# A change to a kernel

A Trainium2 kernel in Tile. Each change is traced through the code before it is run; then its result is given, and at the end why.

## The inputs

From the reference program:

~~~python
D_MODEL = 1024
BATCH = 1
SEQ = 2048
DEPTH = 1
MIX_WIDTH = D_MODEL
HG_WIDTH = MIX_WIDTH // 2
HG_HEAD_DIM = 128
HG_HEADS = HG_WIDTH // HG_HEAD_DIM
HG_EXPAND = 128
HG_FDIM = HG_HEADS * HG_EXPAND
HG_CHUNK = 64
ATT_WIDTH = MIX_WIDTH - HG_WIDTH
ATT_HEAD_DIM = 64
ATT_HEADS = ATT_WIDTH // ATT_HEAD_DIM
DILATED_PAIRS = ((128, 1), (512, 4), (2048, 16))
ATT_BLOCK = 128
D_FF = ((8 * D_MODEL + 3 * 256 - 1) // (3 * 256)) * 256
RMS_EPS = 1e-6
IN_SIZES = (HG_FDIM, HG_FDIM, HG_WIDTH, HG_WIDTH, ATT_WIDTH, ATT_WIDTH, ATT_WIDTH)
IN_WIDTH = HG_FDIM * 2 + HG_WIDTH * 2 + ATT_WIDTH * 3
kernel_name = 'hybrid_hgrn2_dilated_attn_adaln_block'
_first_inputs = setup_inputs
_narrow_inputs = setup_inputs
_drawn_inputs = setup_inputs
def setup_inputs(seed: int = 0) -> dict:
    key = jax.random.key(seed)
    ks = jax.random.split(key, 14)
    def nrm(k, shape, scale):
        return jax.random.normal(k, shape, jnp.float32) * scale
    return {
        'x': nrm(ks[0], (BATCH, SEQ, D_MODEL), 1.0),
        'c': nrm(ks[1], (BATCH, D_MODEL), 1.0),
        'w_ada': nrm(ks[2], (DEPTH, D_MODEL, 6 * D_MODEL), D_MODEL ** -0.5),
        'b_ada': nrm(ks[3], (DEPTH, 6 * D_MODEL), 0.01),
        'norm1_g': 1.0 + nrm(ks[4], (DEPTH, D_MODEL), 0.01),
        'w_in': nrm(ks[5], (DEPTH, D_MODEL, IN_WIDTH), D_MODEL ** -0.5),
        'hg_lb_logits': nrm(ks[6], (DEPTH + 1, HG_FDIM), 0.1),
        'hg_onorm_g': 1.0 + nrm(ks[7], (DEPTH, HG_HEAD_DIM), 0.01),
        'att_onorm_g': 1.0 + nrm(ks[8], (DEPTH, ATT_WIDTH), 0.01),
        'w_out': nrm(ks[9], (DEPTH, MIX_WIDTH, D_MODEL), MIX_WIDTH ** -0.5),
        'norm2_g': 1.0 + nrm(ks[10], (DEPTH, D_MODEL), 0.01),
        'w_gate_up': nrm(ks[11], (DEPTH, D_MODEL, 2 * D_FF), D_MODEL ** -0.5),
        'w_down': nrm(ks[12], (DEPTH, D_FF, D_MODEL), D_FF ** -0.5),
        'final_g': 1.0 + nrm(ks[13], (D_MODEL,), 0.01),
    }
def setup_inputs(seed=0):
    import zlib
    import numpy as np
    out = dict(_first_inputs(seed))
    spreads = {}
    factors = {'b_ada': 3.473,
     'norm1_g': 8.0,
     'hg_lb_logits': 8.0,
     'hg_onorm_g': 8.0,
     'att_onorm_g': 8.0,
     'norm2_g': 8.0,
     'final_g': 5.576}
    for name, (base, spread) in spreads.items():
        noise = np.random.default_rng([zlib.crc32(name.encode()), seed]).standard_normal(out[name].shape)
        drawn = base * np.exp(spread * noise) if base else spread * noise
        out[name] = jnp.asarray(drawn.astype(out[name].dtype))
    for name, factor in factors.items():
        out[name] = (out[name] * factor).astype(out[name].dtype)
    return out
def setup_inputs(seed=0):
    out = dict(_narrow_inputs(seed))
    wider = {'hg_onorm_g': 4.74, 'att_onorm_g': 12.0, 'norm2_g': 5.31, 'final_g': 6.38}
    for name, times in wider.items():
        mean = out[name].mean()
        out[name] = (mean + times * (out[name] - mean)).astype(out[name].dtype)
    return out
def setup_inputs(seed=0):
    import zlib
    import numpy as np
    out = dict(_drawn_inputs(seed))
    spreads = {}
    factors = {}
    for name, (base, spread) in spreads.items():
        noise = np.random.default_rng([zlib.crc32(name.encode()), seed]).standard_normal(out[name].shape)
        drawn = base * np.exp(spread * noise) if base else spread * noise
        out[name] = jnp.asarray(drawn.astype(out[name].dtype))
    for name, factor in factors.items():
        out[name] = (out[name] * factor).astype(out[name].dtype)
    return out
~~~

## The kernel

This version passes the check below. Parts that the changes do not touch are left out, as marked.

~~~python
import itertools
from contextlib import ExitStack, nullcontext
import numpy as np
import concourse.bass as bass
import concourse.tile as tile
from concourse import mybir
from concourse._compat import with_exitstack
F32 = mybir.dt.float32
F32R = mybir.dt.float32r
U32 = mybir.dt.uint32
BF16 = mybir.dt.bfloat16
AF = mybir.ActivationFunctionType
ALU = mybir.AluOpType
PSUM = bass.MemoryType.PSUM
DRAM = bass.MemoryType.DRAM
P = 128
S = 2048
D = 1024
KT = D // P
# ... lines 20 to 25 left out
CH = 512
NCH = S // CH
T = 344
BLK = [(0, 344), (344, 344), (688, 344), (1032, 344), (1376, 336), (1712, 336)]
# ... lines 30 to 35 left out
V_C, V_B, V_G1, V_G2, V_GF, V_L0, V_L1, V_ON, V_AG = 0, 8, 56, 64, 72, 80, 84, 88, 89
V_END = 93
@with_exitstack
def hybrid_block(ctx, tc, xT, small, cst, w_ada, w_ft, w_tk, w_out, w_gu, w_dn, out):
    nc = tc.nc
    act, dve, pool, pe = nc.scalar, nc.vector, nc.gpsimd, nc.tensor
    const = ctx.enter_context(tc.tile_pool(name="const", bufs=1))
    dram = ctx.enter_context(tc.tile_pool(name="dram", bufs=1, space=DRAM))
    act.preload_act_table_set("natural_log_exp_and_others")
    sm = const.tile([P, V_END], F32, name="sm")
    nc.sync.dma_start(out=sm, in_=small)
    mods = const.tile([P, 48], F32, name="mods")
    gs1 = const.tile([P, 8], F32, name="gs1")
    gs2 = const.tile([P, 8], F32, name="gs2")
    eps = const.tile([P, 1], F32, name="eps")
    pool.memset(eps, EPS)
    ones = const.tile([P, P], F32, name="ones")
    pool.memset(ones, 1.0)
    lb = const.tile([P, 4], F32, name="lb")
# ... lines 55 to 62 stand in the diff
        raw = wp.tile([P, 1024], F32, name="wraw", tag="wraw", bufs=raw_bufs)
        nc.sync.dma_start(out=raw, in_=src)
        hi = wp.tile([P, 1024], F32R, name="whi", tag="whi")
        lo = wp.tile([P, 1024], F32R, name="wlo", tag="wlo")
        act.copy(hi, raw)
        tt(lo_eng or pool, lo, raw, hi.bitcast(F32), ALU.subtract)
        return hi, lo
    def rstd_of(psum, dst, n):
        act.activation(dst, psum, AF.Ln, bias=eps, scale=1.0 / n)
        act.activation(dst, dst, AF.Exp, scale=-0.5)
    def ada_sums(pl, cact, gs, bufs, psum, chains=1):
        w = pl.tile([P, 2, 8, P], F32, name="adaw", tag="adaw", bufs=bufs)
        acc = [pl.tile([P, 2, P], F32, name="adaacc", tag="adaacc", bufs=2 * chains) for _ in range(chains)]
        for j, g in enumerate(gs):
            nc.sync.dma_start(out=w[:, j].rearrange("p k c -> p (k c)"), in_=w_ada[g])
        for k in range(8):
            a = acc[k % chains]
            if k < chains:
                dve.tensor_scalar(a, w[:, :, k, :], cact[:, k:k + 1], None, ALU.mult)
            else:
                dve.scalar_tensor_tensor(a, w[:, :, k, :], cact[:, k:k + 1], a, ALU.mult, ALU.add)
        ps = psum()
        for j, a in [(j, a) for j in range(2) for a in range(chains)]:
            pe.matmul(ps[:, j:j + 1], acc[a][:, j, :], ones[:, 0:1], start=j + a == 0, stop=j + a == chains,
                      skip_group_check=True)
        return ps
    def ada_pair(pl, pp, cact, g, bufs):
        ps = ada_sums(pl, cact, (g, g + 1), bufs, lambda: pp.tile([P, CH], F32, name="psM", tag="psM", bufs=1))
# ... lines 91 to 98 left out
    LAST = [15, 3, 0]
    def maxima_steps(qs, kh, mc, ca, psum, junk_tile):
        for lo in range(0, 48, 2):
            ps = psum().rearrange("p (z k) -> p z k", z=2)
            for z in range(2):
# ... lines 104 to 108 left out
                pe.matmul(o, by[br](qs)[:, r, qb], by[br](kh)[:, r, ks], start=z == 0, stop=z == 1,
                          skip_group_check=True)
# ... lines 111 to 125 left out
        mr, m, mh = tiles()
# ... lines 127 to 134 left out
    early = {}
    heads = {}
    def open_attention():
        cc = cq = cqx.enter_context(tc.tile_pool(name="cq", bufs=1, side="right", reuse_waits="tile"))
# ... lines 139 to 165 left out
    SLOTS = (0, 1, 2, 0, 1, 0, 1, 2)
    def prep(hd):
        cq, slot = early["cq"], SLOTS[hd]
# ... lines 169 to 173 left out
        pr, a = hd // 2, slice((hd % 2) * 64, (hd % 2) * 64 + 64)
        for dst, src in ((t["qs"][0:64], qk_d[pr][0]), (t["kh"][0:64], qk_d[4 + pr][0]),
                         (t["qs"][64:128], qk_d[pr][1]), (t["kh"][64:128], qk_d[4 + pr][0])):
            nc.sync.dma_start(out=dst.bitcast(F32), in_=src[a, :])
    def prep_x(hd, slot):
        pr, a = hd // 2, slice((hd % 2) * 64, (hd % 2) * 64 + 64)
        heads[hd]["qx"], heads[hd]["kl"] = slot
        for dst, src in ((slot[0][0:64], qk_d[pr][0]), (slot[1][0:64], qk_d[4 + pr][1])):
            nc.sync.dma_start(out=dst.bitcast(F32), in_=src[a, :])
    def prep_v(hd, br, slot):
        src = v_d[:, hd].rearrange("s z d -> s (z d)")
        dst = slot[:, :, 0:128].bitcast(F32)
        if br == 0:
            nc.sync.dma_start(out=dst, in_=src.rearrange("(j p) d -> p j d", p=P))
        elif br == 1:
            src = src.rearrange("(n p r) d -> p r n d", p=P, r=4)
            for r in range(4):
                nc.sync.dma_start(out=dst[:, 4 * r:4 * r + 4, :], in_=src[:, r])
        else:
            nc.sync.dma_start(out=dst, in_=src.rearrange("(p i) d -> p i d", i=16))
        heads[hd]["v"][br] = slot
    def maxima(hd, psum):
        t = heads[hd]
        yield from maxima_steps(t["qs"], t["kh"], t["mc"], early["consts"][0], psum,
                            lambda: early["cq"].tile([P, 256], F32, name="junk", tag="junk", bufs=2))
    def combine(hd, psum):
        cq = early["cq"]
        combine_max(hd, heads[hd]["mc"], early["consts"][1], psum, lambda: (
            cq.tile([16, 2, P], F32, name="mr", tag="mr", bufs=2), cq.tile([16, P], F32, name="mm", tag="mm", bufs=2),
            cq.tile([16, 2, P], F32R, name="mh", tag="mh", bufs=2)))
# ... lines 204 to 280 stand in the diff
        nc.scalar.dma_start(out=cs, in_=cst[:, 0:C_ATT])
        rst = cp.tile([P, 512], F32, name="rst")
        nc.scalar.dma_start(out=rst, in_=cst[:, C_RST:C_RST + 512])
        ident = cs[:, C_ID:C_ID + P]
        xp = ab.enter_context(tc.tile_pool(name="xp", bufs=1))
        wp = ab.enter_context(tc.tile_pool(name="wp", bufs=2))
        pp = ab.enter_context(tc.tile_pool(name="ppab", bufs=1, space=PSUM))
        cact = cp.tile([P, 8], F32, name="cact")
        c_in = sm[:, V_C:V_C + 8]
        dve.tensor_scalar(cact, c_in, -87.0, None, ALU.max)
        act.activation(cact, cact, AF.Exp, scale=-1.0)
        dve.tensor_scalar(cact, cact, 1.0, None, ALU.add)
        dve.reciprocal(cact, cact)
        tt(dve, cact, cact, c_in, ALU.mult)
        e0 = cp.tile([P, 4], F32, name="e0")
        e1 = cp.tile([P, 4], F32, name="e1")
        mx = cp.tile([P, 4], F32, name="mx")
        l0, l1 = sm[:, V_L0:V_L0 + 4], sm[:, V_L1:V_L1 + 4]
        tt(dve, mx, l0, l1, ALU.max)
        tt(dve, e0, l0, mx, ALU.subtract)
        tt(dve, e1, l1, mx, ALU.subtract)
# ... lines 302 to 307 left out
        hp = ab.enter_context(tc.tile_pool(name="hp", bufs=2))
# ... lines 309 to 315 left out
        def x_stats(c, xs=None):
            ssq = xp.tile([P, CH], F32, name="ssq", tag="ssq", bufs=1)
            for k in range(KT):
# ... lines 319 to 322 left out
                sq = xp.tile([P, CH], F32, name="sq", tag="sq", bufs=2)
# ... lines 324 to 327 left out
            rstd_x[c] = xp.tile([P, CH], F32, name="rstd", tag="rstd", bufs=2)
# ... lines 329 to 354 left out
        with tc.tile_pool(name="ada0", bufs=2) as pl:
# ... lines 356 to 387 left out
        hw = hwx.enter_context(tc.tile_pool(name="hw", bufs=2, side="right", reuse_waits="tile"))
# ... lines 389 to 451 left out
        def hg_project(half, hd, js=(0, 1, 2), xs=None):
# ... lines 453 to 461 left out
        def hg_mix(hd, c, x):
# ... lines 463 to 519 left out
            for n in range(4):
                ts = slice(n * P, (n + 1) * P)
                vn = v[:, n, hd * P:(hd + 1) * P]
                if states[hd] is not None:
                    pe.matmul(o_ps[:, ts], states[hd], q[:, ts], start=n == 0, stop=False, skip_group_check=True)
                pe.matmul(o_ps[:, ts], vn, sc[:, ts], start=n == 0 and states[hd] is None, stop=n == 3,
                          skip_group_check=True)
                if c == NCH - 1 and n == 3:
                    break
                u = pp.tile([P, CH], F32, name="psM", tag="psM", bufs=1)
# ... lines 530 to 532 left out
                    dve.tensor_copy(new, u[:, 0:P])
                else:
                    dve.scalar_tensor_tensor(new, states[hd], eb[:, n * P + 127:n * P + 128], u[:, 0:P],
                                             ALU.mult, ALU.add)
                states[hd] = new
            sq = T("hd", 2)
            act.activation(sq, o_ps, AF.Square)
            ss = pp.tile([P, CH], F32, name="psM", tag="psM", bufs=1)
            pe.matmul(ss, ones, sq, start=True, stop=True)
            rs = T("hd", 2)
            rstd_of(ss, rs, P)
# ... lines 544 to 550 stand in the diff
                token_major(0, 0, (0,))
                first = hg_project(0, 0, (0, 1))
                token_major(0, 0, (1,))
            else:
                token_major(half, 0)
            prev = None
            for hd in range(HG_HEADS):
                xs = hg_project(half, hd, (2,), first) if first and hd == 0 else hg_project(half, hd)
                if prev:
                    for c, x in prev[1].items():
                        hg_mix(prev[0], c, x)
                prev = hd, xs
            return prev
        def first_maxima():
            tags = itertools.cycle(("psL", "psO", "psM"))
            def psum():
                tag = next(tags)
                return pp.tile([P, CH], F32, name=tag, tag=tag, bufs=1)
            hwx.close()
            open_attention()
            for _ in maxima(0, psum):
                pass
            combine(0, psum)
        for half in range(2):
# ... lines 575 to 577 left out
            last = hg_half(half)
# ... lines 579 to 593 left out
    with ax:
        ap = ax.enter_context(tc.tile_pool(name="ap", bufs=1, reuse_waits="tile"))
# ... lines 596 to 598 left out
        for dst, src in zip((mt2, idb2), masks[0]):
# ... lines 600 to 603 left out
        pp = ax.enter_context(tc.tile_pool(name="ppat", bufs=1, space=PSUM, reuse_waits="tile"))
        ORDER, ORDER_7 = (0, 1, 2), (1, 2, 0)
        ATT, FIN, PRE, LAG, NEXT, START, STEPS, LOAD_V = 5, 2, 12, 4, 12, 2, 2, (15, 19, 23)
# ... lines 607 to 609 left out
        def at(delay, f):
            queue.setdefault(now[0] + delay, []).append(f)
        def put_v(hd, i):
            prep_v(hd, (ORDER_7 if hd == 7 else ORDER)[i], vslots[(3 * hd + i) % 4])
        def psS():
            return pp.tile([P, CH], F32, name="psS", tag="psS", bufs=3)
        def branch_steps(hd):
            t = heads[hd]
            mt, idb = masks[hd > 0]
            order = ORDER if hd < 7 else ORDER_7
# ... lines 620 to 627 left out
            def values(grp, ph, pl):
                br = grp[0][0]
                v = t["v"][br]
                for z, (br, r, n) in enumerate(grp):
# ... lines 632 to 634 left out
                    pieces = [(q0, 0, w)] if q0 % CH + w <= CH else [(q0, 0, P), (q0 + P, P, P)]
                    for g0, off, ww in pieces:
                        bk = g0 // CH
                        o = o_bank(bk)[:, g0 % CH:g0 % CH + ww]
                        end = bi % 4 == 3 and off == 0
                        for i, (cols_, mv) in enumerate((((64, 192), ph), ((0, 64), ph), ((64, 192), pl))):
                            pe.matmul(o[0:cols_[1] - cols_[0]], v[:, bi, cols_[0]:cols_[1]], mv[:, z, off:off + ww],
                                      start=not started[bk], stop=end and i == 2, skip_group_check=True)
                            started[bk] = True
                        if end:
                            evac.append((br, bk, o_ps.pop(bk)))
                            if br == order[0]:
                                drain()
            def drain():
                for br, bk, src in evac:
                    if br == 0:
                        dst = acc[:, bk * CH:(bk + 1) * CH]
                    elif br == 1:
                        dst = by[1](acc)[:, bk, :]
                    else:
                        dst = acc.rearrange("p (m r) -> p r m", r=16)[:, 4 * bk:4 * bk + 4, :]
                        src = src.rearrange("p (r m) -> p r m", r=4)
                    if br == order[0]:
                        act.copy(dst, src)
                    else:
                        tt(dve, dst, src, dst, ALU.add)
# ... lines 661 to 668 stand in the diff
                grp = blocks[lo:lo + 2]
                br = grp[0][0]
                ps = pp.tile([P, 2, 256], F32, name="psT", tag="psT", bufs=3)
                wid = 256 if br < 2 else P
                mixed_w = br < 2 and grp[1][2] == LAST[br]
                for z, (br, r, n) in enumerate(grp):
                    w = P if n == LAST[br] else 256
                    kb = slice(n * P, (n + 1) * P)
                    qv = slice(n * P, n * P + w)
                    o = ps[:, z, 0:w]
                    pe.matmul(o, by[br](t["kh"])[:, r, kb], by[br](t["qs"])[:, r, qv], start=z == 0, stop=False,
                              skip_group_check=True)
                    pe.matmul(o, by[br](t["kl"])[:, r, kb], by[br](t["qx"])[:, r, qv], start=False, stop=False,
                              skip_group_check=True)
                    if mixed_w:
                        pe.matmul(o, idb, mt[:, 0:w], start=False, stop=z == 1, skip_group_check=True)
                if not mixed_w:
                    pe.matmul(ps[:, :, 0:wid], idb, mt[:, 0:wid].unsqueeze(1).broadcast_to([P, 2, wid]),
                              start=False, stop=True, skip_group_check=True)
# ... lines 688 to 690 left out
                last = grp[1][2] == LAST[br]
                if br < 2 and not last:
                    parts = [(slice(0, 2), 256)]
                elif br < 2:
                    parts = [(slice(0, 1), 256), (slice(1, 2), P)]
                else:
                    parts = [(slice(0, 2), P)]
                for zs, w in parts:
                    act.activation(p[:, zs, 0:w], ps[:, zs, 0:w], AF.Exp)
                for zs, w in parts:
                    act.copy(ph[:, zs, 0:w], p[:, zs, 0:w])
                def low(parts=parts, p=p, ph=ph, pl=pl, eng=pool if lo // 2 in (POOL_LOW, POOL_LOW_7)[hd == 7] else dve):
                    for zs, w in parts:
                        tt(eng, pl[:, zs, 0:w], p[:, zs, 0:w], ph[:, zs, 0:w].bitcast(F32), ALU.subtract)
                at(1, low)
                at(LAG, lambda grp=grp, ph=ph, pl=pl: values(grp, ph, pl))
                at(LAG + 1, drain)
                yield
            if hd < 7:
                for c in range(NCH):
                    at(LAG + 1 + FIN * c, lambda c=c: finish_head(hd, c))
        def finish_head(hd, c):
            pr, a = hd // 2, (hd % 2) * 64
            acc = heads[hd]["acc"]
            rows = slice(a, a + 64)
            cc = slice(c * CH, (c + 1) * CH)
            rl = ap.tile([64, CH], F32, name="rl", tag="rl", bufs=4)
            act.activation(rl, acc[64:128, cc], AF.Ln)
# ... lines 719 to 725 stand in the diff
        prep(1)
        for hd in range(8):
            after = {} if hd else {1: [lambda: put_v(0, 1)], 2: [lambda: put_v(0, 2)]}
            if hd < 7:
                ms = maxima(hd + 1, psS)
                after[0] = [lambda: prep_x(hd + 1, qks[(hd + 1) % 2])]
                if hd and SLOTS[hd + 1] == SLOTS[hd - 1]:
                    after[0].insert(0, lambda: prep(hd + 1))
                if hd < 6 and SLOTS[hd + 2] != SLOTS[hd]:
                    after.setdefault(NEXT, []).append(lambda: prep(hd + 2))
                for i in range(24):
                    after.setdefault(START + int(i / STEPS), []).append(lambda: next(ms))
                after.setdefault(START + int(24 / STEPS), []).extend([lambda: combine(hd + 1, psS)])
# ... lines 739 to 756 stand in the diff
                for f in after.get(i, []):
                    f()
                for f in queue.pop(now[0], []):
                    f()
                now[0] += 1
# ... lines 762 to 837 stand in the diff
                res.append(a_tile(n))
                late.append(lambda: two_parts(dst, si))
                dst = res[-1]
            p11 = psG(n)
            product(p11, parts(b11), h["11"])
            act.copy(e[0], p11)
            with tc.issue_after(pace[0]) if pace else nullcontext():
                tt(dve, t1, b12, b11, ALU.subtract)
                tt(dve, t2, b22, t1, ALU.subtract)
            p5 = psG(n)
            product(p5, parts(t1), h["S1"])
            p6 = psG(n)
            product(p6, parts(t2), h["S2"])
            tt(dve, e[0], e[0], p6, ALU.add)
            tt(dve, b12, b22, b12, ALU.subtract)
            p7 = psG(n)
            product(p7, parts(b12), h["S3"])
            pace[:] = [tt(dve, e[1], e[0], p7, ALU.add).ins]
            tt(dve, e[2], e[1], p5, ALU.add)
            product(p11, parts(b21), h["12"], start=False)
            act.activation(e[3], p11, AF.Silu)
            tt(dve, b11, t2, b21, ALU.subtract)
            p4 = psG(n)
            product(p4, parts(b11), h["22"])
            tt(dve, e[1], e[1], p4, ALU.subtract)
            silu[:] = [act.activation(e[1], e[1], AF.Silu).ins]
            product(p5, parts(b22), h["S4"], start=False)
            tt(dve, e[0], e[0], p5, ALU.add)
            finish(e[3], e[0])
            finish(e[1], e[2])
            if not wait:
# ... lines 869 to 875 stand in the diff
                    wd[jh] = split(w_dn[g, jh])
                return wd[jh]
            order = [(j, i) for i in range(2) for j in range(8)] if then else \
                [(j, i) for j in range(8) for i in range(2)]
            for step, (j, i) in enumerate(order):
# ... lines 881 to 887 stand in the diff
                    ahi, alo = acts[z][i]
                    pe.matmul(ps, w[z][0][:, ws], ahi, start=z == 0, stop=False)
                    pe.matmul(ps, w[z][0][:, ws], alo, start=False, stop=False)
                    pe.matmul(ps, w[z][1][:, ws], ahi, start=False, stop=z == 1)
# ... lines 892 to 967 stand in the diff
    s, t = np.arange(P)[:, None], np.arange(P)[None, :]
    for lv in range(7):
        h = 1 << lv
        m = (s // (2 * h) == t // (2 * h)) & (s % (2 * h) < h) & (t % (2 * h) >= h)
        if lv == 0:
            m |= s == t
        c[:, C_MASK + lv * P:C_MASK + (lv + 1) * P] = m
    q, k = s, np.arange(256)[None, :]
    d = 128 + q - k
    c[:, C_ATT:C_ATT + 256] = np.where((d >= 0) & (d <= 128), 0.0, NEG)
# ... lines 978 to 981 left out
def cols(v):
    return np.asarray(v).reshape(-1, P).T
def ktiles(w, width):
    w = np.asarray(w)
    k, n = w.shape
    return w.reshape(k // P, P, n // width, width).transpose(2, 1, 0, 3).reshape(n // width, P, -1)
def kernel(**inputs):
# ... lines 989 to 1003 left out
        "w_out": ktiles(a["w_out"][0], P),
# ... lines 1005 to 1008 left out
    feed, args = {}, []
    for name, v in arrays.items():
        v = np.ascontiguousarray(v)
        feed[f"in_{name}"] = v
        args.append(nc.dram_tensor(f"in_{name}", v.shape, F32, kind="ExternalInput").ap())
    args.append(nc.dram_tensor("out_y", (P, 8, S), F32, kind="ExternalOutput").ap())
# ... lines 1015 to 1019 left out
~~~

## The check

Each version is built for the chip and then run in the instruction-level simulator with its race detector on. The run must end, and the outputs must be finite and agree with the reference within bounds. A version can fail by a data race, a semaphore race, a deadlock, NaN or inf, wrong values, a read of memory that it has not written, or a refusal by the build. The simulator fills memory that was never written with NaN and refuses most reads of bytes that still belong to an earlier tile. Tile gives a tile its slot at its first write; tiles of one tag take their slots in the order in which the code first writes them, while other ready work may be reordered; a deadlock over slots is found when the kernel is built. The race detector takes semaphore waits and drains, with what follows from them, as order. Queue order serves between TensorE's matmuls and transposes, except in the row-tile case below; on another engine it does not order a compute instruction's write after an earlier compute instruction's read, whatever the distance. It also counts as data races, when nothing orders them, two engines on one PSUM bank and 32-partition quadrant, reads included; two matmuls from different row tiles of one tiling mode into one bank and quadrant; and two Pool instructions in which different Q7 cores both read or both write the same 16 partitions, the cores being counted from each operand's start partition. A wait on an engine's compute instruction covers its earlier compute instructions. Most reads of SBUF or PSUM bytes last written under another tensor's name are refused, padding included.

## Change 1, to the kernel above

~~~diff
--- before.py
+++ after.py
@@ -55,8 +55,9 @@
     oml = const.tile([P, 4], F32, name="oml")
     qk_d = [[dram.tile([P, S], F32, name=f"qk_d{t}_{z}") for z in range(2)] for t in range(8)]
     v_d = dram.tile([S, 8, 2, 64], F32, name="v_d")
-    hg_d = [dram.tile([P, S], F32, name=f"hg_d{t}") for t in range(4)]
-    at_d = [dram.tile([P, S], F32, name=f"at_d{t}") for t in range(4)]
+    hg_d, at_d = [[[dram.tile([P, CH], F32, name=f"{nm}{t}_{c}") for c in range(NCH)] for t in range(4)]
+                  for nm in ("hg_d", "at_d")]
+    x2_d, h2_d = [[dram.tile([P, KT, CH], F32, name=f"{nm}{c}") for c in range(NCH)] for nm in ("x2_d", "h2_d")]
     def tt(eng, o, a, b, op):
         return eng.tensor_tensor(o, a, b, op)
     def split_w(wp, src, raw_bufs=2, lo_eng=None):
@@ -204,77 +205,62 @@
         for z in range(2):
             nc.sync.dma_start(out=heads[hd]["qx"][64 + 32 * z:65 + 32 * z, :].bitcast(F32),
                               in_=mn_d[hd][z:z + 1, :])
-    cx = ExitStack()
+    cx, wr = ExitStack(), ExitStack()
     cpool, silu = {}, []
-    def c_pool(name, **kw):
-        cpool[name] = cx.enter_context(tc.tile_pool(name=name, bufs=1, reuse_waits="tile", **kw))
+    def c_pool(name, stack=cx, **kw):
+        cpool[name] = stack.enter_context(tc.tile_pool(name=name, bufs=1, reuse_waits="tile", **kw))
         return cpool[name]
     def slot(m, n):
-        hp = cpool[{"11": "hp_1", "12": "hp_1", "S2": "hp_2", "S3": "hp_2"}.get(m, "hp_3")]
-        hi, lo = [hp.tile([P, 4, T], F32R, name=nm, tag=nm + m) for nm in ("chi", "clo")]
+        hi, lo = [cpool["hp"].tile([P, 4, T], F32R, name=nm, tag=nm + m) for nm in ("chi", "clo")]
         return [(hi[:, k, 0:n], lo[:, k, 0:n]) for k in range(4)]
+    def half_of(name):
+        t = cpool[name].tile([P, 2, 4, CH], F32R, name="mx", tag="mx")
+        return [(t[:, 0, k, :], t[:, 1, k, :]) for k in range(4)]
     def raw_w(src):
         raw = cpool["wp"].tile([P, 512], F32, name="wraw", tag="wraw", bufs=7)
         nc.sync.dma_start(out=raw, in_=src)
         return raw
-    def parts(raw, copy=act.copy):
+    def parts(raw, copy=act.copy, eng=pool):
         hi = cpool["wp"].tile([P, 512], F32R, name="whi", tag="whi", bufs=6)
         lo = cpool["wp"].tile([P, 512], F32R, name="wlo", tag="wlo", bufs=6)
         copy(hi, raw)
-        tt(pool, lo, raw, hi.bitcast(F32), ALU.subtract)
+        tt(eng, lo, raw, hi.bitcast(F32), ALU.subtract)
         return hi, lo
-    def split(src):
-        return [parts(raw_w(src[:, z * 512:(z + 1) * 512])) for z in range(2)]
-    def load_mix(src, n):
-        raw = cpool["wk_m"].tile([P, T], F32, name="mraw", tag="mraw", bufs=4)[:, 0:n]
+    def split(src, eng=pool):
+        return [parts(raw_w(src[:, z * 512:(z + 1) * 512]), eng=eng) for z in range(2)]
+    def load_mix(src):
+        raw = cpool["mr"].tile([P, CH], F32, name="mraw", tag="mraw", bufs=6)
         nc.sync.dma_start(out=raw, in_=src)
         return raw
     def two_parts(dst, src, eng=dve, copy=act.copy):
         hi, lo = dst
         copy(hi, src)
         tt(eng, lo, src, hi.bitcast(F32), ALU.subtract)
-    def mix_hg(b, h):
-        t0, n = BLK[b]
-        for k in range(4):
-            two_parts(h[k], load_mix(hg_d[k][:, t0:t0 + n], n))
-    def scratch(name, n, bufs=1):
-        return cpool["wk_m" if name in ("ssq", "sq", "rstd") else "wkc"].tile([P, T], F32, name=name, tag=name, bufs=bufs)[:, 0:n]
-    def rstds_from(ssqs, n, width, tag="rstd", load=False):
-        pss = []
-        for ssq in ssqs:
-            pss.append(cpool["pp_n"].tile([P, CH], F32, name="nps", tag="nps", bufs=1)[:, 0:n])
-            pe.matmul(pss[-1], ones, ssq, start=True, stop=True)
-        rstds = [scratch(tag, n, 2) for _ in ssqs]
-        if load:
-            with tc.issue_after(silu[0]):
-                tc.keep_in_program_order(act.preload_act_table_set("natural_log_exp_and_others"))
-        for rstd, ps in zip(rstds, pss):
-            i = act.activation(rstd, ps, AF.Ln, bias=eps, scale=1.0 / width)
-            if load:
-                tc.keep_in_program_order(i)
-        for rstd in rstds:
-            act.activation(rstd, rstd, AF.Exp, scale=-0.5)
-        return rstds
-    def add_square(box, src, n):
+    def norm_sum(ssq, n):
+        ps = cpool["pp_n"].tile([P, CH], F32, name="nps", tag="nps", bufs=1)[:, 0:n]
+        pe.matmul(ps, ones, ssq, start=True, stop=True)
+        return ps
+    def add_square(box, src, tile_of):
         if "ssq" not in box:
-            box["ssq"] = scratch("ssq", n, 2)
+            box["ssq"] = tile_of("ssq")
             act.activation(box["ssq"], src, AF.Square)
         else:
-            sq = scratch("sq", n, 2)
+            sq = tile_of("sq")
             act.activation(sq, src, AF.Square)
             tt(dve, box["ssq"], box["ssq"], sq, ALU.add)
-    def att_stats(b, load=False):
-        t0, n = BLK[b]
-        box, raws = {}, [load_mix(at_d[k][:, t0:t0 + n], n) for k in range(4)]
-        def squares():
-            for raw in raws:
-                add_square(box, raw, n)
-            return lambda: (raws, rstds_from([box["ssq"]], n, 512, load=load)[0])
-        return squares
-    def mix_att(h, raws, rstd):
+    def mix_tile(name):
+        return cpool["mr"].tile([P, CH], F32, name="a" + name, tag="a" + name, bufs=2 if name == "sq" else 1)
+    def att_squares(raws):
+        box = {}
+        for raw in raws:
+            add_square(box, raw, mix_tile)
+        return box["ssq"]
+    def att_half(dst, raws, ssq):
+        rstd = mix_tile("sq")
+        rstd_of(norm_sum(ssq, CH), rstd, 512)
         for k, raw in enumerate(raws):
             dve.scalar_tensor_tensor(raw, raw, sm[:, V_AG + k:V_AG + k + 1], rstd, ALU.mult, ALU.mult)
-            two_parts(h[k], raw)
+            two_parts(dst[k], raw)
     with ExitStack() as ab:
         cp = ab.enter_context(tc.tile_pool(name="cp", bufs=1))
         cs = cp.tile([P, C_ATT], F32, name="cs")
@@ -544,7 +530,7 @@
             y = T("hy", 2)
             dve.scalar_tensor_tensor(y, o_ps, sm[:, V_ON:V_ON + 1], rs, ALU.mult, ALU.mult)
             tt(dve, y, y, gs, ALU.mult)
-            nc.sync.dma_start(out=hg_d[hd][:, c * CH:(c + 1) * CH], in_=y)
+            nc.sync.dma_start(out=hg_d[hd][c], in_=y)
         def hg_half(half):
             first = None
             if half == 0:
@@ -661,8 +647,8 @@
                     if hd == 7 and br == 0:
                         finish_head(hd, bk)
                         if bk == 0:
-                            at(1, lambda: early.update(att=att_stats(0)))
-                            at(ATT, lambda: early.update(att=early["att"]()))
+                            at(1, lambda: early.update(raws=[load_mix(at_d[k][0]) for k in range(4)]))
+                            at(ATT, lambda: early.update(ssq=att_squares(early["raws"])))
                 evac.clear()
             blocks = sorted(BLOCKS, key=lambda b: order.index(b[0]))
             for lo in range(0, 48, 2):
@@ -719,7 +705,7 @@
             act.activation(rl, rl, AF.Exp, scale=-1.0)
             o = ap.tile([P, CH], F32, name="ao", tag="ao", bufs=4)
             tt(dve if hd == 7 else pool, o[rows, :], acc[0:64, cc], rl, ALU.mult)
-            (nc.scalar if hd == 7 else nc.sync).dma_start(out=at_d[pr][rows, cc], in_=o[rows, :])
+            (nc.scalar if hd == 7 else nc.sync).dma_start(out=at_d[pr][c][rows, :], in_=o[rows, :])
         for n in (3, 2, 1):
             vslots.insert(1, v_slot(ap, n))
         qks.append(qk_slot(ap, 1))
@@ -739,18 +725,19 @@
                 for br, i in enumerate(LOAD_V):
                     after.setdefault(i, []).append(lambda br=br: put_v(hd + 1, br))
             if hd == 7:
-                n = BLK[0][1]
-                mix, raws, ws = [], [], []
+                hgs, raws, ws = {}, [], []
+                FIRST = [(0, 0), (1, 0), (2, 0), (3, 0), (0, 1), (1, 1)]
                 def begin():
                     cqx.close()
-                    for nm in ("hp_1", "wp", "wk_m"):
-                        c_pool(nm, side="right")
-                    mix.extend(slot("11", n) + slot("12", n))
-                    raws.extend(load_mix(hg_d[k][:, 0:n], n) for k in range(4))
-                    raws.extend(raw_w(w_out[j][:, z * 512:(z + 1) * 512]) for j in range(3) for z in range(2))
+                    c_pool("wp", side="right")
+                    c_pool("mr", wr, side="right")
+                    c_pool("hg0", wr, side="right")
+                    hgs[0] = half_of("hg0")
+                    raws.extend(load_mix(hg_d[k][0]) for k in range(4))
+                    raws.extend(raw_w(w_out[j][:, z * 512:(z + 1) * 512]) for j, z in FIRST)
                 after[LAG + 2] = [begin]
                 for k in range(4):
-                    after.setdefault(PRE + k, []).append(lambda k=k: two_parts(mix[k], raws[k], copy=dve.tensor_copy))
+                    after.setdefault(PRE + k, []).append(lambda k=k: two_parts(hgs[0][k], raws[k], copy=dve.tensor_copy))
                 for k in range(6):
                     after.setdefault(PRE + 4 + k, []).append(lambda k=k: ws.append(parts(raws[4 + k], dve.tensor_copy)))
             for i, _ in enumerate(branch_steps(hd)):
@@ -762,76 +749,162 @@
         for i in sorted(queue):
             for f in queue[i]:
                 f()
+    ga1, sh2, ga2 = mods[:, 16:24], mods[:, 24:32], mods[:, 40:48]
+    def product(ps, w, h, start=True, stop=True):
+        for k, (hi, lo) in enumerate(h):
+            ws = slice(k * P, (k + 1) * P)
+            pe.matmul(ps, w[0][:, ws], hi, start=start and k == 0, stop=False, skip_group_check=True)
+            pe.matmul(ps, w[0][:, ws], lo, start=False, stop=False, skip_group_check=True)
+            last = pe.matmul(ps, w[1][:, ws], hi, start=False, stop=stop and k == 3, skip_group_check=True)
+        return last.ins
+    def psG(n):
+        return cpool["ppc"].tile([P, CH], F32, name="psG", tag="psG", bufs=4)[:, 0:n]
+    def load_block(dst, src_d, b):
+        t0, n = BLK[b]
+        for c in range(t0 // CH, (t0 + n - 1) // CH + 1):
+            lo, hi = max(t0, c * CH), min(t0 + n, (c + 1) * CH)
+            nc.sync.dma_start(out=dst[:, :, lo - t0:hi - t0], in_=src_d[c][:, :, lo - c * CH:hi - c * CH])
+        return dst[:, :, 0:n]
+    def operand_pieces(h, blocks, n, temp):
+        t = {}
+        for i, b in enumerate(blocks):
+            for k in range(KT):
+                t[i + 1, k // 4 + 1, k % 4] = b[:, k, :]
+        def piece(m, k):
+            if k == 0:
+                h[m] = slot(m, n)
+            t11, t12, t21, t22 = [t[i, j, k] for i in (1, 2) for j in (1, 2)]
+            if m == "11":
+                v = t11
+            elif m == "S1":
+                v = temp(n)
+                tt(dve, v, t21, t22, ALU.add)
+            elif m == "S3":
+                v = t21
+                tt(dve, v, t11, t21, ALU.subtract)
+            elif m == "S2":
+                v = t11
+                tt(dve, v, t22, t21, ALU.subtract)
+            elif m == "12":
+                v = t12
+            elif m == "22":
+                v = t22
+            else:
+                v = t12
+                tt(dve, v, t12, t11, ALU.subtract)
+            two_parts(h[m][k], v, pool if m in ("22", "S4") else dve)
+        return [lambda m=m, k=k: piece(m, k) for m in ("11", "S1", "S3", "S2", "12", "22", "S4") for k in range(4)]
+    h = {}
+    with ExitStack() as wl:
+        for nm in ("hg1", "at0", "xw0", "xw1", "at1", "wsc"):
+            c_pool(nm, wl)
+        for nm in ("pp_d", "ppc", "pp_n"):
+            c_pool(nm, space=PSUM)
+        def w_tile(name, bufs=2):
+            return cpool["wsc"].tile([P, CH], F32, name=name, tag=name, bufs=bufs)
+        def load_xw(c):
+            x = cpool[f"xw{c % 2}"].tile([P, KT, CH], F32, name="xw", tag="xw")
+            for k in range(KT):
+                nc.sync.dma_start(out=x[:, k, :], in_=xT[:, k, c * CH:(c + 1) * CH])
+            return x
+        def norm_out(c, x, ssq):
+            rstd = w_tile("rstd", 1)
+            rstd_of(norm_sum(ssq, CH), rstd, D)
+            for k in range(KT):
+                v = w_tile("hv")
+                tt(dve, v, x[:, k, :], rstd, ALU.mult)
+                act.activation(v, v, AF.Identity, scale=gs2[:, k:k + 1], bias=sh2[:, k:k + 1])
+                nc.scalar.dma_start(out=h2_d[c][:, k, :], in_=v)
+        wq = {(0, j): [None, None] for j in range(4)}
+        for (j, z), w in zip(FIRST, ws):
+            wq[0, j][z] = w
+        order = [(c, j) for c in range(NCH) for j in range(KT)]
+        def weights(i):
+            for c, j in order[i:i + 3]:
+                w = wq.setdefault((c, j), [None, None])
+                for z in range(2):
+                    if not w[z]:
+                        w[z] = parts(raw_w(w_out[j][:, z * 512:(z + 1) * 512]), eng=dve)
+            return wq[order[i]]
+        xs, ats, boxes = {0: load_xw(0)}, {}, {}
+        begun = []
+        for j in range(4):
+            begun.append(psG(CH))
+            product(begun[-1], wq[0, j][0], hgs[0], True, False)
+        ats[0] = half_of("at0")
+        att_half(ats[0], early["raws"], early["ssq"])
+        pieces = []
+        for i, (c, j) in enumerate(order):
+            if j == 0:
+                box = boxes[c] = {}
+                if c + 1 < NCH:
+                    raws = [load_mix(hg_d[k][c + 1]) for k in range(4)]
+            w = weights(i)
+            if begun:
+                ps = begun.pop(0)
+            else:
+                ps = psG(CH)
+                product(ps, w[0], hgs[c], True, False)
+            end = product(ps, w[1], ats[c], False, True)
+            if c and j == 0:
+                with tc.issue_after(end):
+                    norm_out(c - 1, xs[c - 1], boxes[c - 1]["ssq"])
+            x = xs[c][:, j, :]
+            dve.scalar_tensor_tensor(x, ps, ga1[:, j:j + 1], x, ALU.mult, ALU.add)
+            add_square(box, x, lambda name: w_tile(name, 1 if name == "ssq" else 2))
+            nc.scalar.dma_start(out=x2_d[c][:, j, :], in_=x)
+            if c + 1 < NCH:
+                if j == 0:
+                    hgs[c + 1] = half_of(f"hg{(c + 1) % 2}")
+                if j < 2:
+                    for k in (2 * j, 2 * j + 1):
+                        two_parts(hgs[c + 1][k], raws[k])
+                if j == 2:
+                    raws = [load_mix(at_d[k][c + 1]) for k in range(4)]
+                if j == 3:
+                    ssq = att_squares(raws)
+            if c + 1 < NCH:
+                if j == 3:
+                    xs[c + 1] = load_xw(c + 1)
+                if j == 4:
+                    ats[c + 1] = half_of(f"at{(c + 1) % 2}")
+                    with tc.issue_after(end):
+                        att_half(ats[c + 1], raws, ssq)
+            if c == NCH - 1:
+                if j == 0:
+                    wr.close()
+                    c_pool("hp", side="right")
+                if j == 1:
+                    n = BLK[0][1]
+                    tiles = [cpool[nm].tile([P, KT, CH], F32R if nm == "at0" else F32, name="hr", tag=tag)
+                             for nm, tag in (("at0", "mx"), ("xw0", "xw"))]
+                    tiles[0] = tiles[0].bitcast(F32)
+                    pieces = operand_pieces(h, [load_block(t, h2_d, b) for b, t in enumerate(tiles)], n,
+                                            lambda n: w_tile("hv")[:, 0:n])
+                else:
+                    for _ in range(min(5, len(pieces))):
+                        pieces.pop(0)()
+        norm_out(NCH - 1, xs[NCH - 1], box["ssq"])
+        while pieces:
+            pieces.pop(0)()
     with cx:
-        for nm in ("hp_2", "hp_3"):
-            c_pool(nm, side="right")
-        xp1, xp0, wk, wk_a = [c_pool(nm) for nm in ("xpc1", "xpc0", "wkc", "wk_a")]
-        pp_d, pp, pp_n = [c_pool(nm, space=PSUM) for nm in ("pp_d", "ppc", "pp_n")]
-        ga1, sh2, ga2 = mods[:, 16:24], mods[:, 24:32], mods[:, 40:48]
+        for nm in ("wk_h", "wk_a", "wkc", "xpc0", "xpc1"):
+            c_pool(nm)
+        pp_d, wk_a = cpool["pp_d"], cpool["wk_a"]
+        def hm(n):
+            return cpool["wk_h"].tile([P, T], F32, name="hm", tag="hm", bufs=6)[:, 0:n]
         def a_tile(n):
             return tuple(wk_a.tile([P, T], F32R, name=nm, tag=nm, bufs=8)[:, 0:n] for nm in ("ahi", "alo"))
-        def product(ps, w, h, start=True, stop=True):
-            for k, (hi, lo) in enumerate(h):
-                ws = slice(k * P, (k + 1) * P)
-                pe.matmul(ps, w[0][:, ws], hi, start=start and k == 0, stop=False, skip_group_check=True)
-                pe.matmul(ps, w[0][:, ws], lo, start=False, stop=False, skip_group_check=True)
-                pe.matmul(ps, w[1][:, ws], hi, start=False, stop=stop and k == 3, skip_group_check=True)
-        def psG(n):
-            return pp.tile([P, CH], F32, name="psG", tag="psG", bufs=4)[:, 0:n]
-        def load_x(b):
-            t0, n = BLK[b]
-            xt = (xp0, xp1)[b // 2 % 2].tile([P, 8, T], F32, name="xc", tag=f"xc{b % 2}")
-            nc.sync.dma_start(out=xt[:, :, 0:n], in_=xT[:, :, t0:t0 + n])
-            return xt
-        def w_out_block(b, mix, xt, ws=(), begun=()):
-            n, box = BLK[b][1], {}
-            for j in range(8):
-                w = ws[j] if j < len(ws) else split(w_out[j])
-                ps = begun[j] if j < len(begun) else psG(n)
-                for z in range(j < len(begun), 2):
-                    product(ps, w[z], mix[4 * z:4 * z + 4], z == 0, z == 1)
-                x = xt[:, j, 0:n]
-                dve.scalar_tensor_tensor(x, ps, ga1[:, j:j + 1], x, ALU.mult, ALU.add)
-                add_square(box, x, n)
-            return rstds_from([box["ssq"]], n, D, "rstd2")[0]
-        def modulated(x, rstd, k, n):
-            v = wk_a.tile([P, T], F32, name="hm", tag="hm", bufs=6)[:, 0:n]
-            tt(dve, v, x[:, k, 0:n], rstd, ALU.mult)
-            act.activation(v, v, AF.Identity, scale=gs2[:, k:k + 1], bias=sh2[:, k:k + 1])
-            return v
+        def x_tiles(p):
+            return [cpool[f"xpc{p % 2}"].tile([P, KT, T], F32, name="xc", tag=f"xc{i}") for i in range(2)]
+        def load_blocks(p, src_d):
+            return [load_block(t, src_d, 2 * p + i) for i, t in enumerate(x_tiles(p))]
         pace = []
-        def operands_first(h, x, rstd, n):
-            for z, m in enumerate(("11", "12")):
-                h[m] = slot(m, n)
-                for k in range(4):
-                    two_parts(h[m][k], modulated(x, rstd, k + 4 * z, n))
-        def operands(h, x, rstd, n):
-            for m in ("S1", "S2", "S3", "22", "S4"):
-                h[m] = slot(m, n)
-            def whole(m, k):
-                v = wk_a.tile([P, T], F32, name="hm", tag="hm", bufs=6)[:, 0:n]
-                hi, lo = h[m][k]
-                tt(dve, v, hi.bitcast(F32), lo.bitcast(F32), ALU.add)
-                return v
-            for k in range(4):
-                t21, t22 = modulated(x, rstd, k, n), modulated(x, rstd, k + 4, n)
-                t11 = whole("11", k)
-                s = wk_a.tile([P, T], F32, name="hm", tag="hm", bufs=6)[:, 0:n]
-                tt(dve, s, t21, t22, ALU.add)
-                two_parts(h["S1"][k], s)
-                tt(dve, s, s, t11, ALU.subtract)
-                two_parts(h["S2"][k], s)
-                tt(dve, t21, t11, t21, ALU.subtract)
-                two_parts(h["S3"][k], t21, pool)
-                two_parts(h["22"][k], t22, pool)
-                t12 = whole("12", k)
-                tt(dve, s, t12, s, ALU.subtract)
-                two_parts(h["S4"][k], s, pool)
         def gate_up(f, h, n, wait=False):
             b11, b12 = raw_w(w_gu[f][:, 0:512]), raw_w(w_gu[FT + f][:, 0:512])
             b22, b21 = raw_w(w_gu[FT + f][:, 512:1024]), raw_w(w_gu[f][:, 512:1024])
-            t1, t2 = [wk_a.tile([P, 512], F32, name="wt", tag="wt", bufs=2) for _ in range(2)]
-            e = [wk_a.tile([P, T], F32, name="hm", tag="hm", bufs=6)[:, 0:n] for i in range(4)]
+            t1, t2 = [cpool["wk_h"].tile([P, 512], F32, name="wt", tag="wt", bufs=2) for _ in range(2)]
+            e = [hm(n) for _ in range(4)]
             res, late = [], []
             def finish(si, u):
                 tt(dve, si, si, u, ALU.mult)
@@ -869,7 +942,7 @@
                 for f in late:
                     f()
             return res, late
-        def down(g, acts, xs, n, p, then=None, soon=()):
+        def down(g, acts, xs, n, then=None, soon=(), extra=(), every=1):
             wd = {}
             def weights(jh):
                 if jh not in wd:
@@ -881,7 +954,7 @@
                 if step == 4:
                     for f in soon:
                         f()
-                w, x = weights(j // 4), xs[i][:, j, 0:n]
+                w, x = weights(j // 4), xs[i][:, j, :]
                 ws = slice(j % 4 * P, (j % 4 + 1) * P)
                 ps = pp_d.tile([P, CH], F32, name="psD", tag="psD", bufs=3)[:, 0:n]
                 for z in range(2):
@@ -892,76 +965,71 @@
                 dve.scalar_tensor_tensor(x, ps, ga2[:, j:j + 1], x, ALU.mult, ALU.add)
                 if then:
                     then(i, j)
-        def final_scale(b, xt, rstd):
+                if extra and step % every == every - 1:
+                    extra.pop(0)()
+        def f_tile(n):
+            return lambda name: cpool["wkc"].tile([P, T], F32, name=name, tag=name, bufs=2)[:, 0:n]
+        def final_stats(box, x, j, n):
+            add_square(box, x[:, j, :], f_tile(n))
+            act.activation(x[:, j, :], x[:, j, :], AF.Copy, scale=sm[:, V_GF + j:V_GF + j + 1])
+        def final_rstd(box, n, load):
+            ps = norm_sum(box["ssq"], n)
+            rstd = f_tile(n)("rstd")
+            if load:
+                with tc.issue_after(silu[0]):
+                    tc.keep_in_program_order(act.preload_act_table_set("natural_log_exp_and_others"))
+                tc.keep_in_program_order(act.activation(rstd, ps, AF.Ln, bias=eps, scale=1.0 / D))
+            else:
+                act.activation(rstd, ps, AF.Ln, bias=eps, scale=1.0 / D)
+            act.activation(rstd, rstd, AF.Exp, scale=-0.5)
+            box["rstd"] = rstd
+        def final_scale(b, x, k, rstd):
             t0, n = BLK[b]
-            for k in range(KT):
-                x = xt[:, k, 0:n]
-                tt(pool if b == 4 or k % 3 == 2 else dve, x, x, rstd, ALU.mult)
-                nc.sync.dma_start(out=out[:, k, t0:t0 + n], in_=x)
-        def final_stats(box, x, j, n):
-            add_square(box, x[:, j, 0:n], n)
-            act.activation(x[:, j, 0:n], x[:, j, 0:n], AF.Copy, scale=sm[:, V_GF + j:V_GF + j + 1])
-        def finish(g, acts, xs, n, p):
+            tt(pool if b == 4 or k % 3 == 2 else dve, x[:, k, :], x[:, k, :], rstd, ALU.mult)
+            nc.sync.dma_start(out=out[:, k, t0:t0 + n], in_=x[:, k, :])
+        def finish_steps(p, xs, n):
             boxes = {}, {}
-            for j in range(8):
-                for box, x in zip(boxes, xs):
-                    final_stats(box, x, j, n)
-            for i, rstd in enumerate(rstds_from([box["ssq"] for box in boxes], n, D, load=True)):
-                final_scale(2 * p + i, xs[i], rstd)
-        def mixed(b, mix, *begun):
-            x = load_x(b)
-            return x, w_out_block(b, mix, x, *begun)
-        def mix_of(b, mix, load=False):
-            mix_hg(b, mix[:4])
-            mix_att(mix[4:], *att_stats(b, load=load)()())
-            return mix
-        n = BLK[0][1]
-        ws, begun = [ws[2 * j:2 * j + 2] for j in range(3)], []
-        for w in ws:
-            begun.append(psG(n))
-            product(begun[-1], w[0], mix[:4], True, False)
-        mix_att(mix[4:], *early["att"]())
-        mix1 = mix_of(1, slot("S2", n) + slot("S3", n))
-        x0, rstd0 = mixed(0, mix, ws, begun)
-        left = []
+            steps = [lambda i=i, j=j: final_stats(boxes[i], xs[i], j, n) for i in range(2) for j in range(KT)]
+            steps.insert(11, lambda: final_rstd(boxes[0], n, True))
+            steps += [lambda k=k: final_scale(2 * p, xs[0], k, boxes[0]["rstd"]) for k in range(KT)]
+            steps.insert(20, lambda: final_rstd(boxes[1], n, True))
+            steps += [lambda k=k: final_scale(2 * p + 1, xs[1], k, boxes[1]["rstd"]) for k in range(KT)]
+            return steps
+        last = None
         for p in range(3):
-            n, h = BLK[2 * p][1], {}
-            operands_first(h, x0, rstd0, n)
-            x1, rstd1 = mixed(2 * p + 1, mix1)
-            xs = [x0, x1]
-            if p < 2:
-                nn = BLK[2 * p + 2][1]
-                x0, rstd0 = mixed(2 * p + 2, mix_of(2 * p + 2, [a_tile(nn) for _ in range(8)]))
-            else:
-                finish_args = left[-1]
-                for args in left:
-                    down(*args)
-                left = []
-            operands(h, x1, rstd1, n)
+            n = BLK[2 * p][1]
+            xs = load_blocks(p, x2_d)
+            steps = finish_steps(p - 1, *last) if p else []
             for g in range(11):
                 acts = [gate_up(2 * g, h, n)[0]]
-                if g == 1 and p == 2:
-                    finish(*finish_args)
                 a, late = gate_up(2 * g + 1, h, n, True)
                 acts.append(a)
-                if g == 10 and p < 2:
-                    mix1 = mix_of(2 * p + 3, slot("S2", nn) + slot("S3", nn), True)
-                if g and not (g == 10 and p == 1):
-                    down(*left.pop(), soon=late)
-                else:
+                if g == 0:
                     for f in late:
                         f()
-                left.append((g, acts, xs, n, p))
-            if p == 0:
-                finish_args = left.pop()
-                down(*finish_args)
-                finish(*finish_args)
+                elif g < 10:
+                    down(g - 1, left, xs, n, soon=late, extra=steps, every=2)
+                left = acts if g < 10 else left
+                if g == 6 and p < 2:
+                    raw = load_blocks(p + 1, h2_d)
+            pieces = []
+            if p < 2:
+                h = {}
+                pieces = operand_pieces(h, raw, BLK[2 * p + 2][1], hm)
+            down(9, left, xs, n, soon=late, extra=pieces)
+            if p < 2:
+                down(10, acts, xs, n, extra=pieces)
+                while pieces:
+                    pieces.pop(0)()
+            last = xs, n
         boxes = {}, {}
         def then(i, j):
             final_stats(boxes[i], xs[i], j, n)
             if j == 7:
-                final_scale(4 + i, xs[i], rstds_from([boxes[i]["ssq"]], n, D, load=i == 0)[0])
-        down(*left.pop(), then)
+                final_rstd(boxes[i], n, i == 0)
+                for k in range(KT):
+                    final_scale(4 + i, xs[i], k, boxes[i]["rstd"])
+        down(10, acts, xs, n, then)
 def constants():
     c = np.zeros((P, C_END), np.float32)
     c[:, C_ID:C_ID + P] = np.eye(P)
~~~

### Trace

1. The hunks, in order.
 - DRAM: `hg_d` and `at_d` become 16 tiles each of [P, CH]. New `x2_d` and `h2_d` are four [P, KT, CH] tiles each.
 - Helpers: one pool `hp` replaces `hp_1` to `hp_3`. `half_of` (tag `mx`, 16 KiB) and the `mr` pool (`mraw` 6, `assq` 1, `asq` 2) are new, as are `norm_sum`, `att_squares` and `att_half`.
 - Stores to `hg_d` and `at_d` are re-indexed by chunk. Head 7 prefetches chunk 0 and six weight halves (`FIRST`).
 - A new w_out phase in `wl` uses pools `hg1`, `at0`, `xw0`, `xw1`, `at1`, `wsc` and PSUM `pp_d`, `ppc`, `pp_n`. It writes `x2_d` and `h2_d` and builds the first `h`.
 - The MLP phase reloads blocks from DRAM. `down` takes `extra` work, and the final norm is cut into steps.

2. DRAM coverage. `load_block` for block 1 (t0 344, n 344) visits c = 0 and 1: columns 344:512 go to dst 0:168, and chunk-1 columns 0:176 go to 168:344. Block 4 (1376, 336) visits chunks 2 and 3: 1376:1536 to 0:160, then 0:176 to 160:336. Block 5 starts at 1712 and lies in chunk 3, columns 176:512. Every read column is written, since `norm_out` stores all eight k for each of four chunks, the last one after the loop. `x2_d` is stored for each (c, j). `at_d[pr][c][rows, :]` receives both 64-row halves; head 7 finishes chunk 0 one step before the `at(1, ...)` load, and head 6 finishes through the queue early in head 7. All producers precede their readers in code.

3. Stack order of pools. On the right, `begin` closes `cqx`, then opens `wp` (cx), `mr` (wr) and `hg0` (wr). At c = 3, j = 0 `wr.close()` takes off the two top pools and `hp` lands above `wp`. Is `hg0` or `mr` still wanted then? `hgs[3]` lives in `hg1`. The last `load_mix` belongs to c = 2, and its `att_half` is traced at c = 2, j = 4. `norm_out(2)` uses neither. Neither pool is touched later.

4. SBUF at the peak of the changed part (`wl` with `hp` open).
 - Left: five 16384-byte pools are 81920; `wsc` has ssq 1, sq 2, rstd 1, hv 2, that is 6 × 2048 = 12288. Sum 94208.
 - Right: `wp` is (7 + 6 + 6) × 2048 = 38912; `hp` is 14 × 4 × 344 × 4 = 77056. Sum 115968.
 - `const`, padded to 32 bytes: 384 + 192 + 32 + 32 + 32 + 512 + 32 + 32 = 1248.
 The total is 211424 against 208 KiB = 212992, by the Trainium skill's SBUF page, which gives about 208 KiB usable. It fits with 1568 bytes left. At `begin` the right side is 38912 + 18432 + 16384 = 73728, where the earlier code had 22016 + 38912 + 13760 = 74688, so that point shrinks. In the MLP the left side is 12352 + 22016 + 8256 + 44032 = 86656; with 115968 and const this is 203872.

5. PSUM: `pp_d` 3, `ppc` 4, `pp_n` 1, eight banks. `begun` takes all four psG banks, each with its own start at k = 0, and the later product passes start=False into the same bank. No second group shares it. The fifth psG waits for the DVE add of i = 0, which needs only the second product of i = 0. No cycle.

6. Weight slots: `ws` fills all six `whi` slots. `begun` releases the four z = 0 ones: (0,0), (1,0), (2,0), (3,0). At i = 0 `weights` creates (2,1); at i = 1, (3,1); at i = 2, both halves of j = 4; at i = 3, both of j = 5. At i = 4 steps 4, 5 and 6 need six slots, and all of step 3 was used earlier. In a middle trip i+2 takes the slots of i-1. No wait points forward.

7. `mraw`, six slots: four hg raws, then four attention raws. The seventh and eighth wait for hg raws consumed by `two_parts` at `PRE`. At c = 0 the four raws for chunk 1 find two free slots and two held by `early["raws"]`; `att_half(ats[0])` stands before the loop and frees them. Later, hg raws are consumed at j = 0 and 1, attention raws are loaded at j = 2 and used by j = 4. `assq` has one slot: its next first write, at j = 3, follows the matmul of the earlier `att_half`. `wsc` ssq has one slot too, and `norm_out(c - 1)` is traced before `add_square` of chunk c. Closed.

8. `issue_after(end)`: does the added edge form a cycle? It covers PE instructions in the block, which is the `norm_sum` matmul. `end` needs weights, `hgs[c]` and `ats[c]`, none of which come from that norm: at c, j = 4 the block makes `ats[c + 1]`, and at j = 0 it makes `h2_d[c - 1]`. No cycle.

9. Reuse of `xw` and `at0`. `load_xw(c + 1)` at j = 3 takes the slot of `xs[c - 1]`, last read by `norm_out(c - 1)` at j = 0 and by its x2 stores. At c = 3, j = 1 tiles named `hr` take `at0` (`ats[2]` finished; chunk 3 uses `at1`) and `xw0` (`xs[2]` finished). Only columns 0:344 are loaded and only 0:n read, so no padding under an old name is read. The F32R tile is bitcast to F32 and feeds only elementwise reads; matmuls take the `hi`/`lo` tiles.

10. Operand algebra, in place. S1 = t21 + t22. S3 writes t21 := t11 - t21. S2 writes t11 := t22 - t21, that is t22 - t11 + old t21, the old S1 - t11. `"11"` was split before this. `"12"` is split, then S4 writes t12 := t12 - S2, as the old code did. The list runs all four k of one m before the next m, and t11[k] touches only its own k. Pieces: 28, with 5 at each of j = 2 to 7, so they finish. Values agree.

11. MLP order. g = 0 runs `late`; g = 1 to 9 run `down(0)` to `down(8)`; after the loop come `down(9)`, then `down(10)` (for p = 2 with `then`). Eleven groups, each once. `ahi` has 8 slots: four for g-1, four for g. New `h` slots are written only after `gate_up(21)` is traced. Could a temp `hm` displace an `e` tile still needed by `late`? Steps 0 to 3 pop only `"11"`, which needs no temp; at step 4 `soon` runs before the first S1 piece. Closed by `if step == 4`.

12. Final steps: 16 + 1 + 8 + 1 + 8 = 34, eight per `down`, emptied during g = 5. The `load_blocks(p + 1, h2_d)` at g = 6 reuses the tiles of `last` after that. The second rstd at index 20 follows box 1's stats, which end at index 16; its scales come later. The p = 1 `xs` loads into `xpc1` after every piece has read `raw`. In the p = 2 tail (`then`) the second Ln has no explicit preload; the Trainium skill's ScalarE page says a load is put before every activation that needs one.

13. Nothing found breaks. The riskiest access is the chunk-3 reuse of `at0`/`xw0` beside the new `hp` pool, closed by `ats[3]` lying in `at1`, by `norm_out(2)` at j = 0, and by 211424 bytes against 212992. Remaining doubt is in that thin margin. A pass is expected.

Verdict before the run: it passes the check (chance of passing: 82 in 100).

### Result

The version passed the check. It also gave the right result on a Trainium2 chip.

## Why change 1 passed

A near version was refused by the build:

~~~text
ValueError: Not enough space for pool "hp" with 75.25 kb per partition, max_allocated=0 in MemoryType.SB. There was 70.625 kb per partition left
  Pool allocated at kernel.py:211
  line 1084, in kernel: hybrid_block(tc, *args)
~~~

From that version to this one:

~~~diff
--- before.py
+++ after.py
@@ -847,7 +847,10 @@
                 product(ps, w[0], hgs[c], True, False)
             end = product(ps, w[1], ats[c], False, True)
+            if c and j == 0:
+                with tc.issue_after(end):
+                    norm_out(c - 1, xs[c - 1], boxes[c - 1]["ssq"])
             x = xs[c][:, j, :]
             dve.scalar_tensor_tensor(x, ps, ga1[:, j:j + 1], x, ALU.mult, ALU.add)
-            add_square(box, x, w_tile)
+            add_square(box, x, lambda name: w_tile(name, 1 if name == "ssq" else 2))
             nc.scalar.dma_start(out=x2_d[c][:, j, :], in_=x)
             if c + 1 < NCH:
@@ -861,7 +864,4 @@
                 if j == 3:
                     ssq = att_squares(raws)
-            if c and j == 1:
-                with tc.issue_after(end):
-                    norm_out(c - 1, xs[c - 1], boxes[c - 1]["ssq"])
             if c + 1 < NCH:
                 if j == 3:
@@ -881,5 +881,5 @@
                     tiles[0] = tiles[0].bitcast(F32)
                     pieces = operand_pieces(h, [load_block(t, h2_d, b) for b, t in enumerate(tiles)], n,
-                                            lambda n: w_tile("hs")[:, 0:n])
+                                            lambda n: w_tile("hv")[:, 0:n])
                 else:
                     for _ in range(min(5, len(pieces))):
~~~

The tightest place of the changed part is its SBUF peak at chunk 3, where `c_pool("hp", side="right")` opens while every `wl` pool and `wp` still stand. The pool needs 14 × 5504 = 77056 bytes, the message's 75.25 kb. The rule is the builder's: a pool must fit in what is left per partition.

The near version held nine 2048-byte tiles in `wsc`: two each of ssq, sq, `hv` and `hs`, and one rstd. The message reports 70.625 kb left, 4.625 kb short. This version holds six: `w_tile("hv")` drops the `hs` pair, and `1 if name == "ssq" else 2` drops one ssq. That frees 6 KiB, so 76.625 kb stands against 75.25 kb, with 1.375 kb (1408 bytes) spare. Dropping only the `hs` pair would free 4 KiB and still fall short (not run).

One ssq slot is plainly sound here because `norm_out(c - 1, ...)` moved from j = 1 to j = 0, before `add_square` of chunk c. At j = 1 the new chunk's ssq would be first written while the old one still awaited its `norm_sum` matmul, traced later, so the order would no longer rule out a slot deadlock (not run). `wr.close()` before `hp` opens is the other release, and its pools have no later use.

The trace in hindsight. The forecast was right. Step 4 decided it by adding up the peak, and step 7 gave the order that makes a single ssq slot safe.

Step 4 is false in "It fits with 1568 bytes left": the message plus the 6 KiB saved gives 1408. The 160-byte difference lies in the exact limit. Step 13 repeats it in "211424 bytes against 212992". The other recounted sums hold: 115968 on the right, 94208 on the left, 28 pieces, 34 final steps. The result settles the thin-margin doubt. Steps 4 and 13 rested on an approximate limit.

To carry over. When a change opens a large pool while other pools stay live, sum every tag at its buffer count at that point. Where a tag is cut to one slot, check that the old tile's last reader is traced before the new tile's first write.
